# A change to a kernel

A Trainium2 kernel in Tile. Each change is traced through the code before it is run; then its result is given, and at the end why.

## The inputs

From the reference program:

~~~python
D_MODEL = 1024
BATCH = 1
SEQ = 256
DEPTH = 2
HEAD_DIM = 64
NA_HEADS = 8
NA_WIDTH = NA_HEADS * HEAD_DIM
GRID_W = 64
NA_KH_MAX = 8
NA_KW = 16
NA_QCOLS = 16
NA_KCOLS = NA_QCOLS + NA_KW
SW_HEADS = 8
SW_KV_HEADS = 2
SW_GROUP = SW_HEADS // SW_KV_HEADS
SW_WIDTH = SW_HEADS * HEAD_DIM
SW_KV_WIDTH = SW_KV_HEADS * HEAD_DIM
SW_WINDOW = 128
SW_BLOCK = 128
ROT_DIM = HEAD_DIM // 4
ROPE_THETA = 500000.0
OFF_QNA = NA_WIDTH
OFF_KNA = 2 * NA_WIDTH
OFF_VNA = 3 * NA_WIDTH
OFF_QSW = OFF_VNA + SW_WIDTH
OFF_KSW = OFF_QSW + SW_KV_WIDTH
OFF_VSW = OFF_KSW + SW_KV_WIDTH
N_BRANCHES = 2
PROJ_COLS = OFF_VSW + N_BRANCHES * D_MODEL
D_FF_DENSE = 2816
N_EXPERTS = 8
TOP_K = 2
D_FF_EXPERT = 3584
N_DENSE_LAYERS = (DEPTH + 1) // 2
N_MOE_LAYERS = DEPTH // 2
DEEPNORM_ALPHA = (2 * DEPTH) ** 0.25
DEEPNORM_BETA = (8 * DEPTH) ** -0.25
LN_EPS = 1e-5
NEG_INF = -1e30
kernel_name = "hybrid_natten_swa_moe_deepnorm"
~~~

The reference program's inputs, by name, type and shape:

~~~text
x: float32 [1, 256, 1024]
emb_ln_g: float32 [1024]
emb_ln_b: float32 [1024]
w_in: float32 [2, 1024, 4352]
b_gate: float32 [2, 2048]
na_rpb: float32 [2, 8, 15, 31]
sw_sink: float32 [2, 8]
w_branch_na: float32 [2, 512, 1024]
w_branch_sw: float32 [2, 512, 1024]
w_out: float32 [2, 1024, 1024]
ln1_g: float32 [2, 1024]
ln1_b: float32 [2, 1024]
ffn_w_gate: float32 [1, 1024, 2816]
ffn_w_up: float32 [1, 1024, 2816]
ffn_w_down: float32 [1, 2816, 1024]
moe_router: float32 [1, 1024, 8]
moe_w_gate: float32 [1, 8, 1024, 3584]
moe_w_up: float32 [1, 8, 1024, 3584]
moe_w_down: float32 [1, 8, 3584, 1024]
ln2_g: float32 [2, 1024]
ln2_b: float32 [2, 1024]
~~~

## The kernel

This version passes the check below.

~~~python
import math
from contextlib import ExitStack
import numpy as np
import concourse.bass as bass
import concourse.tile as tile
from concourse import mybir
from concourse.bass import ds
from concourse._compat import with_exitstack
F32 = mybir.dt.float32
F32R = mybir.dt.float32r
BF16 = mybir.dt.bfloat16
I32 = mybir.dt.int32
AF = mybir.ActivationFunctionType
OP = mybir.AluOpType
AX = mybir.AxisListType
S, D, DEPTH = 256, 1024, 2
KC = D // 128
HD = 64
NH = 8
GRID_W, NA_KW = 64, 16
PROJ = 4352
FD, FE, NE = 2816, 3584, 8
ALPHA = (2 * DEPTH) ** 0.25
EPS = 1e-5
NEG = -1e30
RPB_R, RPB_C = 15, 31
SLOTS = 128
C_COS, C_SIN, C_SWM, C_NAM, C_TRI, C_IOTA, C_ID, C_J, C_LOW, C_END = np.cumsum(
    [0, 16, 16, 512, 64, 128, 128, 128, 128, 64]).tolist()
def make_consts():
    c = np.zeros((128, C_END), np.float32)
    inv = np.float32(1.0) / (np.float32(500000.0) ** (np.arange(0, 16, 2, dtype=np.float32) / np.float32(16)))
    ang = np.arange(S, dtype=np.float32)[:, None] * inv[None, :].astype(np.float32)
    c[:, C_COS:C_SIN] = np.cos(ang).reshape(2, 128, 8).transpose(1, 0, 2).reshape(128, 16)
    c[:, C_SIN:C_SWM] = np.sin(ang).reshape(2, 128, 8).transpose(1, 0, 2).reshape(128, 16)
    q = np.arange(S)[:, None]
    k = np.arange(S)[None, :]
    m = np.where(np.abs(q - k) <= 128, 0.0, NEG).astype(np.float32)
    c[:, C_SWM:C_NAM] = m.reshape(2, 128, S).transpose(1, 0, 2).reshape(128, 512)
    qc = GRID_W - 1 - np.arange(128)[:, None] % GRID_W
    kc = np.arange(GRID_W)[None, :]
    st = np.clip(qc - NA_KW // 2, 0, GRID_W - NA_KW)
    c[:, C_NAM:C_TRI] = np.where((kc >= st) & (kc < st + NA_KW), 0.0, NEG)
    p = np.arange(128)
    c[:, C_TRI:C_IOTA] = (p[:, None] < p[None, :])
    c[:, C_IOTA:C_ID] = p[None, :] + 1
    c[:, C_ID:C_J] = np.eye(128)
    c[p, C_J + p + 63 - 2 * (p % 64)] = 1.0
    c[:, C_LOW:C_END] = (np.arange(8)[None, :] < np.arange(8)[:, None]).reshape(1, 64)
    return c
@with_exitstack
def tile_encoder(ctx: ExitStack, tc: tile.TileContext, x_in, emb_g, emb_b, w_in, b_gate, na_rpb, sw_sink,
                 w_bna, w_bsw, w_out, ln1_g, ln1_b, ffn_g, ffn_u, ffn_d, router, moe_g, moe_u, moe_d,
                 ln2_g, ln2_b, pcol_in, consts_in, out):
    nc = tc.nc
    pe, act, dve, pool = nc.tensor, nc.scalar, nc.vector, nc.gpsimd
    cp = ctx.enter_context(tc.tile_pool(name="consts", bufs=1))
    wp = ctx.enter_context(tc.tile_pool(name="weights", bufs=4))
    xp = ctx.enter_context(tc.tile_pool(name="xres", bufs=1))
    sp = ctx.enter_context(tc.tile_pool(name="small", bufs=4))
    pp = ctx.enter_context(tc.tile_pool(name="psum", bufs=4, space=bass.MemoryType.PSUM))
    def mm_bank():
        return pp.tile([128, 512], F32, tag="mm", name="mm")
    def acc_bank(i):
        return pp.tile([128, 512], F32, tag=f"a{i}", name=f"a{i}", bufs=1)
    flip = [0]
    def tr_bank():
        flip[0] ^= 1
        return acc_bank(2 + flip[0])
    def y_bank():
        flip[0] ^= 1
        return acc_bank(flip[0])
    xt = xp.tile([128, 2, D], F32, name="x")
    xsrc = x_in[0].rearrange("(t p) d -> p t d", p=128)
    nc.sync.dma_start(xt[:, 0], xsrc[:, 0])
    act.dma_start(xt[:, 1], xsrc[:, 1])
    cst = cp.tile([128, C_END], F32, name="cst")
    nc.sync.dma_start(cst, consts_in)
    pcol = cp.tile([128, 96], F32, name="pcol")
    act.dma_start(pcol, pcol_in)
    ident = cst[:, C_ID:C_J]
    rev = cst[:, C_J:C_LOW]
    tri = cst[:, C_TRI:C_IOTA]
    iota = cst[:, C_IOTA:C_ID]
    low = cst[:, C_LOW:C_END].rearrange("p (e f) -> p e f", e=NE)
    cos = cst[:, C_COS:C_SIN].rearrange("p (t f) -> p t f", t=2)
    sin = cst[:, C_SIN:C_SWM].rearrange("p (t f) -> p t f", t=2)
    swm = cst[:, C_SWM:C_NAM].rearrange("p (t k) -> p t k", t=2)
    nam = cst[:, C_NAM:C_TRI]
    sinks = cp.tile([128, DEPTH, NH], F32, name="sinks")
    pool.dma_start(sinks, sw_sink.rearrange("l h -> (l h)").partition_broadcast(128))
    revr = cp.tile([128, 128], F32R, name="revr")
    dve.tensor_copy(revr, rev)
    eps = cp.tile([128, 1], F32, name="eps")
    dve.memset(eps, EPS)
    hold = []
    def hold_back(n, a, v):
        hold[:] = [n, a.ins, v.ins]
    splitters = []
    extra = []
    turn = [0]
    only_extra = [None]
    def raw_tile(room=None):
        turn[0] += 1
        if room or (room is None and len(extra) > 1 and turn[0] % 8 < 4):
            return extra[0].tile([128, 2048], F32, tag="xraw", name="xraw")
        return wp.tile([128, 2048], F32, tag="raw", name="raw")
    def load_w(src, a, b):
        raw = raw_tile(only_extra[0])[:, :a * b].rearrange("p (a b) -> p a b", a=a)
        nc.sync.dma_start(raw, src)
        hi = wp.tile([128, 2048], F32R, tag="hi", name="hi")[:, :a * b].rearrange("p (a b) -> p a b", a=a)
        lo = wp.tile([128, 2048], F32R, tag="lo", name="lo")[:, :a * b].rearrange("p (a b) -> p a b", a=a)
        behind, after = hold and hold[0] <= 0, hold[1:]
        if hold:
            hold[0] -= 1
            if hold[0] < -8:
                hold.clear()
        with ExitStack() as es:
            if behind:
                es.enter_context(tc.issue_after(after[0]))
            act.activation(hi, raw, AF.Copy)
        with ExitStack() as es:
            if behind:
                es.enter_context(tc.issue_after(after[1]))
            (splitters.pop() if splitters else dve).tensor_sub(lo, raw, hi)
        return hi, lo
    def mm3(o, lh, ll, rh, rl, first, last):
        pe.matmul(o, lh, rh, start=first, stop=False)
        pe.matmul(o, lh, rl, start=False, stop=False)
        pe.matmul(o, ll, rh, start=False, stop=last)
    sq = []
    def ln_stats(v):
        st = sp.tile([128, 2, 6], F32, name="bnst")
        mv = sp.tile([128, 2], F32, name="bnmv")
        rs = sp.tile([128, 1], F32, name="bnrs")
        for i in range(2):
            dve.bn_stats(st[:, i], v[:, i * 512:(i + 1) * 512])
        dve.bn_aggr(mv, st)
        sq[:] = [act.activation(rs, mv[:, 1:2], AF.Sqrt, bias=eps)]
        dve.reciprocal(rs, rs)
        return mv[:, 0:1], rs
    def ln_norm(v):
        mean, rs = ln_stats(v)
        return sq[0], dve.tensor_scalar(v, v, mean, rs, op0=OP.subtract, op1=OP.mult)
    def bcast(v):
        g = xp.tile([128, D], F32, tag="gb", name="gb", bufs=1)
        pool.dma_start(g, v.partition_broadcast(128))
        return g
    def ln_apply(x, gsrc, bsrc, eng):
        g = bcast(gsrc)
        for t in range(2):
            eng.tensor_mul(x[:, t], x[:, t], g)
        b = bcast(bsrc)
        for t in range(2):
            eng.tensor_add(x[:, t], x[:, t], b)
    def ln_col(ln, c):
        return pcol[:, ln * 16 + c:ln * 16 + c + 1], pcol[:, ln * 16 + 8 + c:ln * 16 + 9 + c]
    def to_xT(x, ln, full=None):
        if full is None:
            hi = xp.tile([128, KC, S], F32R, tag="xTh", name="xTh")
            lo = xp.tile([128, KC, S], F32R, tag="xTl", name="xTl")
        for c2 in range(KC // 2):
            ps = mm_bank().rearrange("p (c s) -> p c s", c=2)
            for t in range(2):
                for i in range(2):
                    c = 2 * c2 + i
                    pe.transpose(ps[:, i, t * 128:(t + 1) * 128], x[:, t, c * 128:(c + 1) * 128], ident)
            if full is not None:
                f = full[:, 2 * c2:2 * c2 + 2]
            else:
                f = sp.tile([128, 2, S], F32, tag="xTf", name="xTf", bufs=2)
            for i in range(2):
                c = 2 * c2 + i
                g, b = ln_col(ln, c)
                if full is not None and i:
                    dve.tensor_scalar(f[:, i], ps[:, i], g, b, op0=OP.mult, op1=OP.add)
                else:
                    a = act.activation(f[:, i], ps[:, i], AF.Identity, bias=b, scale=g)
            if full is None:
                dve.tensor_copy(hi[:, 2 * c2:2 * c2 + 2], f)
                v = dve.tensor_sub(lo[:, 2 * c2:2 * c2 + 2], f, hi[:, 2 * c2:2 * c2 + 2])
        if full is None:
            hold_back(2, a, v)
            return hi, lo
    def residual(x, accs):
        for t in range(2):
            for n in range(2):
                sl = x[:, t, n * 512:(n + 1) * 512]
                dve.scalar_tensor_tensor(sl, sl, ALPHA, accs[2 * t + n], op0=OP.mult, op1=OP.add)
            a, v = ln_norm(x[:, t])
        hold_back(2, a, v)
    def mixer(l, xh, xl, x, mp, close_attention):
        ap = open_pool("att%d" % l, 1, "right")
        win = w_in[l].rearrange("(c p) n -> p c n", p=128)
        def proj_x(c0, n, evict):
            pss = [mm_bank() for _ in range(2)]
            for kh in range(2):
                wh, wl = load_w(win[:, kh * 4:kh * 4 + 4, c0:c0 + n], 4, n)
                for t in range(2):
                    for k in range(4):
                        c = kh * 4 + k
                        tk = slice(t * 128, (t + 1) * 128)
                        mm3(pss[t][:, :n], xh[:, c, tk], xl[:, c, tk], wh[:, k], wl[:, k], c == 0, c == 7)
            for t in range(2):
                evict(t, pss[t][:, :n])
        def proj_w(c0, evict):
            wh, wl = load_w(win[:, :, c0:c0 + 256], 8, 256)
            ps = mm_bank().rearrange("p (m s) -> p m s", m=2)
            for m in range(2):
                for c in range(KC):
                    cs = slice(m * 128, (m + 1) * 128)
                    mm3(ps[:, m], wh[:, c, cs], wl[:, c, cs], xh[:, c], xl[:, c], c == 0, c == 7)
            evict(ps)
        qksw = ap.tile([128, 2, 10, HD], F32, tag="qksw", name="qksw")
        vsw = ap.tile([128, 2, 2, HD], F32, name="vsw")
        vna = ap.tile([128, 2, NH, HD], F32, name="vna")
        qkT = ap.tile([128, 2, 4, S], F32, tag="qkT", name="qkT")
        qsT = ap.tile([128, 4, S], F32, name="qsT")
        ksT = ap.tile([128, 2, S], F32, name="ksT")
        gl = mp.tile([128, 16, S], F32, name="gl")
        def ev_kv(t, ps):
            act.activation(qksw[:, t, 8:10].rearrange("p h d -> p (h d)"), ps[:, :128], AF.Copy)
            act.activation(vsw[:, t].rearrange("p h d -> p (h d)"), ps[:, 128:256], AF.Copy)
        def ev_q(t, ps):
            act.activation(qksw[:, t, 0:8].rearrange("p h d -> p (h d)"), ps, AF.Copy, scale=0.125)
        proj_x(2048, 256, ev_kv)
        proj_x(1536, 512, ev_q)
        x1, x2 = qksw[:, :, :, 0:8], qksw[:, :, :, 8:16]
        cb = cos[:, :, None, :].to_broadcast([128, 2, 10, 8])
        sb = sin[:, :, None, :].to_broadcast([128, 2, 10, 8])
        rope = ap.tile([128, 3, 2, 10, 8], F32, tag="pt", name="rope", bufs=2)
        ra, rb, rc = (rope[:, i] for i in range(3))
        dve.tensor_mul(ra, x1, cb)
        dve.tensor_mul(rb, x2, sb)
        dve.tensor_mul(rc, x1, sb)
        dve.tensor_sub(x1, ra, rb)
        dve.tensor_mul(ra, x2, cb)
        dve.tensor_add(x2, ra, rc)
        kdup = ap.tile([128, 2, 2, 2, HD], F32, tag="pt", name="kdup", bufs=2)
        for i in range(2):
            dve.tensor_copy(kdup[:, :, :, i], qksw[:, :, 8:10])
        for c2 in range(3):
            ps = tr_bank().rearrange("p (c s) -> p c s", c=2)
            for i in range(2):
                for t in range(2):
                    ts = slice(t * 128, (t + 1) * 128)
                    src = qksw[:, t, 4 * c2 + 2 * i:4 * c2 + 2 * i + 2] if c2 < 2 else kdup[:, t, i]
                    pe.transpose(ps[:, i, ts], src.rearrange("p h d -> p (h d)"), ident)
            act.activation(qsT[:, 2 * c2:2 * c2 + 2] if c2 < 2 else ksT, ps, AF.Copy)
        def attend(c, qT, kT, v, sc, add, sink):
            nm = sp.tile([128, 4], F32, name="nm")
            src = []
            if add is None:
                nbh = ap.tile([128, 2, 2, S], F32R, tag="qksw", name="nbh")
            for i in range(2):
                pr = slice(i * 64, (i + 1) * 64)
                ps = mm_bank().rearrange("p (t s) -> p t s", t=2)
                if add is None:
                    nbl = sp.tile([128, 2, S], F32R, tag="xTf", name="nbl", bufs=2)
                    act.activation(nbh[:, i], sc[:, i], AF.Copy)
                    dve.tensor_sub(nbl, sc[:, i], nbh[:, i])
                    pe.matmul(ps, revr, nbh[:, i], start=True, stop=False)
                    pe.matmul(ps, revr, nbl, start=False, stop=False)
                for qt in range(2):
                    pe.matmul(ps[:, qt], qT[pr, qt * 128:(qt + 1) * 128], kT[pr], start=add is not None,
                              stop=add is not None or qt == 1)
                if add is None:
                    dve.reduce_max(nm[:, 2 * i:2 * i + 2], ps, axis=AX.X)
                    src += [ps[:, 0], ps[:, 1]]
                else:
                    dve.tensor_add(sc[:, i], ps, add)
            sc4 = sc.rearrange("p i t s -> p (i t) s")
            den = sp.tile([128, 4], F32, name="den")
            rec = sp.tile([128, 4], F32, name="rec")
            if add is not None:
                src = [sc4[:, j] for j in range(4)]
                dve.reduce_max(nm, sc4, axis=AX.X)
            if sink is not None:
                sk = sink.to_broadcast([128, 2, 2])
                dve.tensor_tensor(nm.rearrange("p (i t) -> p i t", i=2), nm.rearrange("p (i t) -> p i t", i=2), sk,
                                  op=OP.max)
            dve.tensor_scalar(nm, nm, -1.0, None, op0=OP.mult)
            for j in range(4):
                act.activation(sc4[:, j], src[j], AF.Exp, bias=nm[:, j:j + 1], accum_out=den[:, j:j + 1])
            if sink is not None:
                es = sp.tile([128, 4], F32, name="es")
                dve.tensor_tensor(es.rearrange("p (i t) -> p i t", i=2), nm.rearrange("p (i t) -> p i t", i=2), sk,
                                  op=OP.add)
                act.activation(es, es, AF.Exp)
                dve.tensor_add(den, den, es)
            dve.reciprocal(rec, den)
            dve.tensor_mul(sc4, sc4, rec[:, :, None].to_broadcast([128, 4, S]))
            yb = y_bank()[:, :S]
            pts = []
            for i in range(2):
                ps = tr_bank().rearrange("p (k s) -> p k s", k=2)
                for kc in range(2):
                    for qt in range(2):
                        pe.transpose(ps[:, kc, qt * 128:(qt + 1) * 128], sc[:, i, qt, kc * 128:(kc + 1) * 128], ident)
                pt = ap.tile([128, 2, S], F32, tag="pt", name="pt", bufs=2)
                act.activation(pt, ps, AF.Copy)
                pts.append(pt)
            for kc in range(2):
                for i in range(2):
                    pe.matmul(yb[i * 64:(i + 1) * 64], v(kc, i), pts[i][:, kc], start=kc == 0, stop=kc == 1)
            return yb
        def split_y(yb, yh, yl):
            act.activation(yh, yb, AF.Copy)
            dve.tensor_sub(yl, yb, yh)
        swh = mp.tile([128, 4, S], F32R, name="swh")
        swl = mp.tile([128, 4, S], F32R, name="swl")
        nah = mp.tile([128, 4, S], F32R, name="nah")
        nal = mp.tile([128, 4, S], F32R, name="nal")
        def sw_pair(c):
            sc = ap.tile([128, 2, 2, S], F32, tag="sc", name="sc", bufs=3)
            yb = attend(c, qsT[:, c], ksT[:, c // 2], lambda kc, i: vsw[:, kc, c // 2], sc, swm,
                        sinks[:, l, 2 * c:2 * c + 2, None])
            split_y(yb, swh[:, c], swl[:, c])
        def na_bias(c):
            sc = ap.tile([128, 2, 2, S], F32, tag="sc", name="nb", bufs=3)
            for qt in range(2):
                for r in range(2):
                    for i in range(2):
                        off = ((l * NH + 2 * c + i) * RPB_R + 7 - 2 * qt - r) * RPB_C + 15 - 63
                        src = bass.AP(tensor=na_rpb.tensor, offset=na_rpb.offset + off,
                                      ap=[[1, 64], [RPB_C, 4], [1, 64]])
                        pool.dma_start(sc[r * 64:(r + 1) * 64, i, qt].rearrange("p (k c) -> p k c", k=4), src)
            v = sc.rearrange("p i t (k c) -> p (i t k) c", k=4)
            pool.tensor_add(v, v, nam[:, None, :].to_broadcast([128, 16, 64]))
            return sc
        def na_pair(c, sc):
            yb = attend(c, qkT[:, 0, c], qkT[:, 1, c], lambda kc, i: vna[:, kc, 2 * c + i], sc, None, None)
            split_y(yb, nah[:, c], nal[:, c])
        nbs = {0: na_bias(0), 1: na_bias(1)}
        def ev_vna(t, ps):
            act.activation(vna[:, t].rearrange("p h d -> p (h d)"), ps, AF.Copy)
        sw_pair(0)
        proj_x(1024, 512, ev_vna)
        for c in range(4):
            if c:
                sw_pair(c)
            proj_w(c * 256, lambda ps, c=c: act.activation(
                qkT[:, c // 2, 2 * (c % 2):2 * (c % 2) + 2], ps, AF.Copy, scale=0.125 if c < 2 else 1.0))
        for j in range(8):
            if j % 2 == 0:
                c = j // 2
                na_pair(c, nbs.pop(c))
                if c < 2:
                    nbs[c + 2] = na_bias(c + 2)
            def ev_gate(ps, j=j):
                for m in range(2):
                    act.activation(gl[:, 2 * j + m], ps[:, m], AF.Identity,
                                   bias=pcol[:, 64 + l * 16 + 2 * j + m:65 + l * 16 + 2 * j + m])
            proj_w(2304 + j * 256, ev_gate)
        close_attention(ap)
        for i in range(2):
            sl = gl[:, 8 * i:8 * i + 8]
            act.activation(sl, sl, AF.Sigmoid)
        gl2 = gl.rearrange("p (b m) s -> p b m s", b=2)
        mh = xp.tile([128, KC, S], F32R, tag="xTh", name="mh")
        ml = xp.tile([128, KC, S], F32R, tag="xTl", name="ml")
        for n in range(2):
            ws = [load_w(wb[l].rearrange("(c p) n -> p c n", p=128)[:, :, n * 512:(n + 1) * 512], 4, 512)
                  for wb in (w_bna, w_bsw)]
            for mi in range(4):
                m = n * 4 + mi
                cs = slice(mi * 128, (mi + 1) * 128)
                ps = mm_bank().rearrange("p (b s) -> p b s", b=2)
                for b, (yh, yl) in enumerate(((nah, nal), (swh, swl))):
                    wh, wl = ws[b]
                    for c in range(4):
                        mm3(ps[:, b], wh[:, c, cs], wl[:, c, cs], yh[:, c], yl[:, c], c == 0, c == 3)
                tm = sp.tile([128, 2, S], F32, tag="xTf", name="tm", bufs=2)
                dve.tensor_mul(tm, ps, gl2[:, :, m])
                dve.tensor_add(tm[:, 0], tm[:, 0], tm[:, 1])
                act.activation(mh[:, m], tm[:, 0], AF.Copy)
                dve.tensor_sub(ml[:, m], tm[:, 0], mh[:, m])
        wo = w_out[l].rearrange("(c p) n -> p c n", p=128)
        wos = [[load_w(wo[:, kh * 4:kh * 4 + 4, n * 512:(n + 1) * 512], 4, 512) for kh in range(2)] for n in range(2)]
        accs = [acc_bank(i) for i in range(4)]
        for t in range(2):
            tk = slice(t * 128, (t + 1) * 128)
            for n in range(2):
                for c in range(KC):
                    wh, wl = wos[n][c // 4]
                    mm3(accs[2 * t + n], mh[:, c, tk], ml[:, c, tk], wh[:, c % 4], wl[:, c % 4], c == 0, c == 7)
        residual(x, accs)
    pools = {}
    def open_pool(name, bufs, side):
        es = ExitStack()
        p = es.enter_context(tc.tile_pool(name=name, bufs=bufs, side=side, reuse_waits="tile"))
        pools[name] = es
        return p
    def dense_ffn(x, xh, xl, fp):
        wg = ffn_g[0].rearrange("(c p) n -> p c n", p=128)
        wu = ffn_u[0].rearrange("(c p) n -> p c n", p=128)
        wd = ffn_d[0].rearrange("(c p) n -> p c n", p=128)
        accs = [acc_bank(i) for i in range(4)]
        NJ = FD // 256
        for j in range(NJ):
            gh, gl = load_w(wg[:, :, j * 256:(j + 1) * 256], 8, 256)
            uh, ul = load_w(wu[:, :, j * 256:(j + 1) * 256], 8, 256)
            hh = fp.tile([128, 2, S], F32R, name="hh", bufs=3)
            hl = fp.tile([128, 2, S], F32R, name="hl", bufs=3)
            for m in range(2):
                cs = slice(m * 128, (m + 1) * 128)
                ps = mm_bank().rearrange("p (b s) -> p b s", b=2)
                for b, (wh, wl) in enumerate(((gh, gl), (uh, ul))):
                    for c in range(KC):
                        mm3(ps[:, b], wh[:, c, cs], wl[:, c, cs], xh[:, c], xl[:, c], c == 0, c == 7)
                h = fp.tile([128, S], F32, name="h", bufs=3)
                act.activation(h, ps[:, 0], AF.Silu)
                dve.tensor_mul(h, h, ps[:, 1])
                act.activation(hh[:, m], h, AF.Copy)
                dve.tensor_sub(hl[:, m], h, hh[:, m])
            dh, dl = load_w(wd[:, 2 * j:2 * j + 2], 2, 1024)
            for t in range(2):
                tk = slice(t * 128, (t + 1) * 128)
                for n in range(2):
                    ns = slice(n * 512, (n + 1) * 512)
                    for m in range(2):
                        mm3(accs[2 * t + n], hh[:, m, tk], hl[:, m, tk], dh[:, m, ns], dl[:, m, ns],
                            j == 0 and m == 0, j == NJ - 1 and m == 1)
        residual(x, accs)
    for t in range(2):
        ln_norm(xt[:, t])
    xh, xl = to_xT(xt, 0)
    ln_apply(xt, emb_g, emb_b, pool)
    with tc.tile_pool(name="mix0", bufs=1) as mp:
        mixer(0, xh, xl, xt, mp, lambda ap: pools["att0"].close())
    xh, xl = to_xT(xt, 1)
    ln_apply(xt, ln1_g[0], ln1_b[0], pool)
    with tc.tile_pool(name="ffn0", bufs=1) as fp:
        dense_ffn(xt, xh, xl, fp)
    xh, xl = to_xT(xt, 2)
    ln_apply(xt, ln2_g[0], ln2_b[0], pool)
    def prefetch_room(ap):
        pools["att1"].close()
        extra.append(open_pool("wextra", 4, "right"))
        ctx.push(pools["wextra"])
    with tc.tile_pool(name="mix1", bufs=1, reuse_waits="tile") as mp:
        mixer(1, xh, xl, xt, mp, prefetch_room)
    ep = ctx.enter_context(tc.tile_pool(name="moe", bufs=1, reuse_waits="tile"))
    wr = ep.tile([128, KC, 32], F32, name="wr")
    pool.memset(wr, 0.0)
    pool.dma_start(wr[:, :, 0:NE], router[0].rearrange("(c p) e -> p c e", p=128))
    ones = ep.tile([128, 128], BF16, name="ones")
    pool.memset(ones, 1.0)
    trib = ep.tile([128, 128], BF16, name="trib")
    pool.tensor_copy(trib, tri)
    xth = ep.tile([128, 2, D], F32R, name="xth")
    xtl = ep.tile([128, 2, D], F32R, name="xtl")
    for t in range(2):
        act.activation(xth[:, t], xt[:, t], AF.Copy)
        pool.tensor_sub(xtl[:, t], xt[:, t], xth[:, t])
    xfull = xp.tile([128, KC, S], F32, tag="xTh", name="xfull")
    to_xT(xt, 3, full=xfull)
    ps = mm_bank()
    for c in range(KC):
        r = slice(32 * (c % 4), 32 * (c % 4) + 32)
        pe.matmul(ps[r, :S], wr[:, c], xfull[:, c], start=c < 4, stop=c >= 4)
    lgT = sp.tile([128, S], F32, tag="xTf", name="lgT", bufs=2)
    dve.tensor_copy(lgT, ps[:, :S])
    ps = tr_bank().rearrange("p (t g e) -> p t g e", t=4, g=4)
    for t in range(2):
        pe.transpose(ps[:, t].rearrange("p g e -> p (g e)"), lgT[:, t * 128:(t + 1) * 128], ident)
    lg = ep.tile([128, 2, NE], F32, name="lg")
    dve.tensor_reduce(lg, ps[:, 0:2, :, 0:NE].rearrange("p t g e -> p t e g"), axis=AX.X, op=OP.add)
    gt = sp.tile([128, 2, NE, NE], F32, tag="xTf", name="gt", bufs=2)
    eq = ep.tile([128, 2, NE, NE], F32, name="eq")
    this = lg[:, :, :, None].to_broadcast([128, 2, NE, NE])
    other = lg[:, :, None, :].to_broadcast([128, 2, NE, NE])
    dve.tensor_tensor(eq, other, this, op=OP.is_equal)
    dve.tensor_tensor(gt, other, this, op=OP.is_gt)
    dve.tensor_tensor(eq, eq, low[:, None].to_broadcast([128, 2, NE, NE]), op=OP.mult)
    dve.tensor_add(gt, gt, eq)
    rank = ep.tile([128, 2, NE], F32, name="rank")
    dve.tensor_reduce(rank, gt, axis=AX.X, op=OP.add)
    Ab = ep.tile([128, 2, NE], BF16, name="Ab")
    dve.tensor_scalar(Ab, rank, 1.5, None, op0=OP.is_lt)
    A = ep.tile([128, 2, NE], F32, name="A")
    dve.tensor_scalar(A, rank, 1.5, None, op0=OP.is_lt)
    ps = mm_bank()
    pe.matmul(ps[:, 0:8], trib, Ab[:, 0], start=True, stop=True)
    pe.matmul(ps[:, 8:16], ones, Ab[:, 0], start=True, stop=False)
    pe.matmul(ps[:, 8:16], trib, Ab[:, 1], start=False, stop=True)
    pe.matmul(ps[:, 16:24], ones, Ab[:, 0], start=True, stop=False)
    pe.matmul(ps[:, 16:24], ones, Ab[:, 1], start=False, stop=True)
    pos = ep.tile([128, 2, NE], F32, name="pos")
    dve.scalar_tensor_tensor(pos, ps[:, :16].rearrange("p (t e) -> p t e", t=2), 1.0, A, op0=OP.add, op1=OP.mult)
    cnt_f = ep.tile([128, NE], F32, name="cnt_f")
    hold_act = [act.activation(cnt_f, ps[:, 16:24], AF.Copy)]
    def route_weights():
        oh = [ep.tile([128, 2, NE], F32, name=f"oh{i}") for i in range(2)]
        v = [ep.tile([128, 2], F32, name=f"v{i}") for i in range(2)]
        tmp = ep.tile([128, 2, NE], F32, name="rt_tmp")
        for i in range(2):
            dve.tensor_scalar(oh[i], rank, float(i), None, op0=OP.is_equal)
            dve.tensor_mul(tmp, oh[i], lg)
            dve.reduce_sum(v[i], tmp, axis=AX.X)
        w1 = ep.tile([128, 2], F32, name="w1")
        e2 = v[1]
        dve.tensor_sub(e2, v[1], v[0])
        with tc.issue_after(hold_act[1].ins):
            act.activation(e2, e2, AF.Exp)
        dve.tensor_scalar(w1, e2, 1.0, None, op0=OP.add)
        dve.reciprocal(w1, w1)
        dve.tensor_mul(e2, e2, w1)
        comb = ep.tile([128, 2, NE], F32, name="comb")
        dve.tensor_mul(comb, oh[0], w1[:, :, None].to_broadcast([128, 2, NE]))
        dve.tensor_mul(tmp, oh[1], e2[:, :, None].to_broadcast([128, 2, NE]))
        dve.tensor_add(comb, comb, tmp)
        cmax = ep.tile([128, 1], F32, name="cmax")
        dve.reduce_max(cmax, cnt_f, axis=AX.X)
        cmi = ep.tile([128, 1], I32, name="cmi")
        dve.tensor_copy(cmi, cmax)
        return comb, cmi
    def gather(S_sel, n):
        gh = xp.tile([128, KC, 256], F32R, tag="xTh", name="geh")[:, :, :n]
        gl = xp.tile([128, KC, 256], F32R, tag="xTl", name="gel")[:, :, :n]
        for c2 in range(KC // 2):
            cs = slice(2 * c2, 2 * c2 + 2)
            ps = mm_bank().rearrange("p (c s) -> p c s", c=2)[:, :, :n]
            f = sp.tile([128, 2, S], F32, tag="xTf", name="gef", bufs=2)[:, :, :n]
            for i in range(2):
                c = 2 * c2 + i
                for k, src in enumerate((xth, xtl)):
                    for t in range(2):
                        pe.matmul(ps[:, i], src[:, t, c * 128:(c + 1) * 128], S_sel[:, t], start=k + t == 0,
                                  stop=k + t == 2)
                g, b = ln_col(3, c)
                a = act.activation(f[:, i], ps[:, i], AF.Identity, bias=b, scale=g)
            dve.tensor_copy(gh[:, cs], f)
            dve.tensor_sub(gl[:, cs], f, gh[:, cs])
        return gh, gl, a
    def select(S_sel, sl, pcols, base):
        for t in range(2):
            if base:
                v = dve.tensor_scalar(S_sel[:, t, sl], iota, float(base), pcols(t), op0=OP.add, op1=OP.is_equal)
            else:
                v = dve.tensor_scalar(S_sel[:, t, sl], iota, pcols(t), None, op0=OP.is_equal)
        return v
    NJ = FE // 512
    def expert_start(S_sel):
        ST = ep.tile([128, S], F32R, name="ST", bufs=2)
        ps = tr_bank()
        for t in range(2):
            pe.transpose(ps[:, t * 128:(t + 1) * 128], S_sel[:, t].bitcast(F32), ident)
        dve.tensor_copy(ST, ps[:, :S])
        return ST
    def gate_up(wg, wu, gh, gl, j):
        pss = []
        for w in (wg, wu):
            ps = mm_bank()
            for kh in range(2):
                wh, wl = load_w(w[:, kh * 4:kh * 4 + 4, j * 512:(j + 1) * 512], 4, 512)
                for k in range(4):
                    c = kh * 4 + k
                    mm3(ps, gh[:, c], gl[:, c], wh[:, k], wl[:, k], c == 0, c == 7)
            pss.append(ps)
        h = ep.tile([128, 512], F32, name="eh", bufs=2)
        act.activation(h, pss[0], AF.Silu)
        dve.tensor_mul(h, h, pss[1])
        return h
    def h_split(h):
        ps = tr_bank()
        for m in range(4):
            pe.transpose(ps[:, m * 128:(m + 1) * 128], h[:, m * 128:(m + 1) * 128], ident)
        hh = ep.tile([128, 512], F32R, tag="ehh", name="ehh", bufs=3)
        hl = ep.tile([128, 512], F32R, tag="ehl", name="ehl", bufs=3)
        act.activation(hh, ps, AF.Copy)
        dve.tensor_sub(hl, ps, hh)
        return hh, hl
    def down(wd, hh, hl, yb, j):
        for dhf in range(2):
            dh, dl = load_w(wd[:, 4 * j + 2 * dhf:4 * j + 2 * dhf + 2], 2, 1024)
            for k in range(2):
                m = 2 * dhf + k
                ms = slice(m * 128, (m + 1) * 128)
                for n in range(2):
                    ns = slice(n * 512, (n + 1) * 512)
                    mm3(yb[n], hh[:, ms], hl[:, ms], dh[:, k, ns], dl[:, k, ns],
                        j == 0 and m == 0, j == NJ - 1 and m == 3)
    def expert_end(ST, yb, ccols):
        ys = []
        for n in range(2):
            yh = ep.tile([128, 512], F32R, tag="ehh", name="yeh", bufs=3)
            yl = ep.tile([128, 512], F32R, tag="ehl", name="yel", bufs=3)
            act.activation(yh, yb[n], AF.Copy)
            dve.tensor_sub(yl, yb[n], yh)
            ys.append((yh, yl))
        for t in range(2):
            tk = slice(t * 128, (t + 1) * 128)
            for n in range(2):
                ns = slice(n * 512, (n + 1) * 512)
                ps = mm_bank()
                pe.matmul(ps, ST[:, tk], ys[n][0], start=True, stop=False)
                pe.matmul(ps, ST[:, tk], ys[n][1], start=False, stop=True)
                dve.scalar_tensor_tensor(xt[:, t, ns], ps, ccols(t), xt[:, t, ns], op0=OP.mult, op1=OP.add)
    mgv = moe_g[0].rearrange("e (c p) n -> p e c n", p=128)
    muv = moe_u[0].rearrange("e (c p) n -> p e c n", p=128)
    mdv = moe_d[0].rearrange("e (c p) n -> p e c n", p=128)
    def pair_start(pi):
        Sp = ep.tile([128, 2, 256], F32R, name="Sp", bufs=2)
        for i in range(2):
            e = 2 * pi + i
            v = select(Sp, slice(i * 128, (i + 1) * 128), lambda t: pos[:, t, e:e + 1], 0)
        gh, gl, a = gather(Sp, 256)
        if pi == 0:
            hold.clear()
            hold_act.append(a)
        return Sp, (gh, gl)
    extra.append(True)
    turn[0] = -1
    splitters[:] = [pool, pool, pool, dve]
    pair = pair_start(0)
    comb, cmi = route_weights()
    ln_apply(xt, ln1_g[1], ln1_b[1], pool)
    for t in range(2):
        pool.tensor_scalar(xt[:, t], xt[:, t], ALPHA, None, op0=OP.mult)
    late = None
    for e in range(NE):
        Sp, (gh, gl) = pair
        hs = slice(e % 2 * 128, e % 2 * 128 + 128)
        for j in range(NJ):
            h = gate_up(mgv[:, e], muv[:, e], gh[:, :, hs], gl[:, :, hs], j)
            if j == NJ - 1 and e % 2 and e + 1 < NE:
                pair = pair_start(e // 2 + 1)
            if late:
                late()
            if j == 0:
                ST = expert_start(Sp[:, :, hs])
                yb = [acc_bank(n) for n in range(2)]
            def late(e=e, j=j, h=h, ST=ST, yb=yb):
                hh, hl = h_split(h)
                down(mdv[:, e], hh, hl, yb, j)
                if j == NJ - 1:
                    expert_end(ST, yb, lambda t: comb[:, t, e:e + 1])
    late()
    gf = bcast(ln2_g[1])
    bf = raw_tile(False)[:, :D]
    pool.dma_start(bf, ln2_b[1].partition_broadcast(128))
    cnt = nc.values_load(cmi[0:1, 0:1], min_val=0, max_val=S)
    with tc.If(cnt > SLOTS):
        only_extra[0] = True
        with tc.For_i(0, NE, 1) as e:
            pe_col = ep.tile([128, 2, 1], F32, name="pe_col")
            ce_col = ep.tile([128, 2, 1], F32, name="ce_col")
            dve.tensor_copy(pe_col, pos[:, :, ds(e, 1)])
            dve.tensor_copy(ce_col, comb[:, :, ds(e, 1)])
            Sp = ep.tile([128, 2, 256], F32R, name="Sp", bufs=2)
            select(Sp, slice(0, 128), lambda t: pe_col[:, t], SLOTS)
            gh, gl, _ = gather(Sp[:, :, 0:128], 128)
            wg, wu, wd = (w[:, ds(e, 1)].rearrange("p e c n -> p (e c) n") for w in (mgv, muv, mdv))
            ST = expert_start(Sp[:, :, 0:128])
            yb = [acc_bank(n) for n in range(2)]
            for j in range(NJ):
                hh, hl = h_split(gate_up(wg, wu, gh, gl, j))
                down(wd, hh, hl, yb, j)
            expert_end(ST, yb, lambda t: ce_col[:, t])
    ov = out[0].rearrange("(t p) d -> p t d", p=128)
    for t in range(2):
        mean, rs = ln_stats(xt[:, t])
        for n in range(2):
            ns = slice(n * 512, (n + 1) * 512)
            v = xt[:, t, ns]
            dve.scalar_tensor_tensor(v, v, mean, gf[:, ns], op0=OP.subtract, op1=OP.mult)
            dve.scalar_tensor_tensor(v, v, rs, bf[:, ns], op0=OP.mult, op1=OP.add)
            nc.sync.dma_start(ov[:, t, ns], v)
_INS = ["x", "emb_ln_g", "emb_ln_b", "w_in", "b_gate", "na_rpb", "sw_sink", "w_branch_na", "w_branch_sw", "w_out",
        "ln1_g", "ln1_b", "ffn_w_gate", "ffn_w_up", "ffn_w_down", "moe_router", "moe_w_gate", "moe_w_up",
        "moe_w_down", "ln2_g", "ln2_b"]
_OUTS = [((1, S, D), "float32")]
def kernel(**inputs):
    import numpy as _np
    import concourse.bacc as _bacc
    import concourse.tile as _tile
    from concourse import mybir as _mybir
    from concourse.bass_utils import run_bass_kernel_spmd as _run
    nc = _bacc.Bacc("TRN2", target_bir_lowering=False, num_devices=1)
    arrays, args = {}, []
    cols = [inputs["emb_ln_g"], inputs["emb_ln_b"]]
    for w, l in (("ln1", 0), ("ln2", 0), ("ln1", 1)):
        cols += [inputs[w + "_g"][l], inputs[w + "_b"][l]]
    cols += [v for v in inputs["b_gate"]]
    laid = {"consts": make_consts(),
            "pcol": _np.ascontiguousarray(_np.concatenate([_np.asarray(v).reshape(-1, 128) for v in cols]).T)}
    for name in _INS + ["pcol", "consts"]:
        a = laid[name] if name in laid else _np.ascontiguousarray(inputs[name])
        arrays[f"in_{name}_dram"] = a
        args.append(nc.dram_tensor(f"in_{name}_dram", a.shape, _mybir.dt.from_np(a.dtype), kind="ExternalInput").ap())
    for i, (shape, dtype) in enumerate(_OUTS):
        dt = _mybir.dt.from_np(_np.dtype(dtype))
        args.append(nc.dram_tensor(f"out_{i}_dram", shape, dt, kind="ExternalOutput").ap())
    with _tile.TileContext(nc) as tc:
        tile_encoder(tc, *args)
    r = _run(nc, [arrays], core_ids=[0])
    return r.results[0]["out_0_dram"]
~~~

## The check

Each version is built for the chip and then run in the instruction-level simulator with its race detector on. The run must end, and the outputs must be finite and agree with the reference within bounds. A version can fail by a data race, a semaphore race, a deadlock, NaN or inf, wrong values, a read of memory that it has not written, or a refusal by the build. The simulator fills memory that was never written with NaN and refuses most reads of bytes that still belong to an earlier tile. Tile gives a tile its slot at its first write; tiles of one tag take their slots in the order in which the code first writes them, while other ready work may be reordered; a deadlock over slots is found when the kernel is built.

## Change 1, to the kernel above

~~~diff
--- before.py
+++ after.py
@@ -252,18 +252,21 @@
             src = []
             if add is None:
                 nbh = ap.tile([128, 2, 2, S], F32R, tag="qksw", name="nbh")
-            for i in range(2):
-                pr = slice(i * 64, (i + 1) * 64)
-                ps = mm_bank().rearrange("p (t s) -> p t s", t=2)
-                if add is None:
+            pss = [mm_bank().rearrange("p (t s) -> p t s", t=2) for _ in range(2)]
+            if add is None:
+                for i in range(2):
                     nbl = sp.tile([128, 2, S], F32R, tag="xTf", name="nbl", bufs=2)
                     act.activation(nbh[:, i], sc[:, i], AF.Copy)
                     dve.tensor_sub(nbl, sc[:, i], nbh[:, i])
-                    pe.matmul(ps, revr, nbh[:, i], start=True, stop=False)
-                    pe.matmul(ps, revr, nbl, start=False, stop=False)
-                for qt in range(2):
-                    pe.matmul(ps[:, qt], qT[pr, qt * 128:(qt + 1) * 128], kT[pr], start=add is not None,
+                    pe.matmul(pss[i], revr, nbh[:, i], start=True, stop=False)
+                    pe.matmul(pss[i], revr, nbl, start=False, stop=False)
+            for qt in range(2):
+                for i in range(2):
+                    pr = slice(i * 64, (i + 1) * 64)
+                    pe.matmul(pss[i][:, qt], qT[pr, qt * 128:(qt + 1) * 128], kT[pr], start=add is not None,
                               stop=add is not None or qt == 1)
+            for i in range(2):
+                ps = pss[i]
                 if add is None:
                     dve.reduce_max(nm[:, 2 * i:2 * i + 2], ps, axis=AX.X)
                     src += [ps[:, 0], ps[:, 1]]
@@ -518,7 +521,7 @@
     def gather(S_sel, n):
         gh = xp.tile([128, KC, 256], F32R, tag="xTh", name="geh")[:, :, :n]
         gl = xp.tile([128, KC, 256], F32R, tag="xTl", name="gel")[:, :, :n]
-        for c2 in range(KC // 2):
+        def step(c2):
             cs = slice(2 * c2, 2 * c2 + 2)
             ps = mm_bank().rearrange("p (c s) -> p c s", c=2)[:, :, :n]
             f = sp.tile([128, 2, S], F32, tag="xTf", name="gef", bufs=2)[:, :, :n]
@@ -532,7 +535,8 @@
                 a = act.activation(f[:, i], ps[:, i], AF.Identity, bias=b, scale=g)
             dve.tensor_copy(gh[:, cs], f)
             dve.tensor_sub(gl[:, cs], f, gh[:, cs])
-        return gh, gl, a
+            return a
+        return gh, gl, [lambda c2=c2: step(c2) for c2 in range(KC // 2)]
     def select(S_sel, sl, pcols, base):
         for t in range(2):
             if base:
@@ -566,12 +570,13 @@
         ps = tr_bank()
         for m in range(4):
             pe.transpose(ps[:, m * 128:(m + 1) * 128], h[:, m * 128:(m + 1) * 128], ident)
-        hh = ep.tile([128, 512], F32R, tag="ehh", name="ehh", bufs=3)
-        hl = ep.tile([128, 512], F32R, tag="ehl", name="ehl", bufs=3)
+        hh = ep.tile([128, 512], F32R, tag="ehh", name="ehh", bufs=2)
+        hl = ep.tile([128, 512], F32R, tag="ehl", name="ehl", bufs=2)
         act.activation(hh, ps, AF.Copy)
         dve.tensor_sub(hl, ps, hh)
         return hh, hl
-    def down(wd, hh, hl, yb, j):
+    def down(wd, hh, hl, yb, j, between=()):
+        between = list(between)
         for dhf in range(2):
             dh, dl = load_w(wd[:, 4 * j + 2 * dhf:4 * j + 2 * dhf + 2], 2, 1024)
             for k in range(2):
@@ -581,21 +586,23 @@
                     ns = slice(n * 512, (n + 1) * 512)
                     mm3(yb[n], hh[:, ms], hl[:, ms], dh[:, k, ns], dl[:, k, ns],
                         j == 0 and m == 0, j == NJ - 1 and m == 3)
-    def expert_end(ST, yb, ccols):
-        ys = []
+                if between:
+                    between.pop(0)()
+    def expert_out(yb):
+        yh = ep.tile([128, 2, 512], F32R, name="yeh")
+        yl = xp.tile([128, 2, 512], F32R, tag="gb", name="yel", bufs=1)
         for n in range(2):
-            yh = ep.tile([128, 512], F32R, tag="ehh", name="yeh", bufs=3)
-            yl = ep.tile([128, 512], F32R, tag="ehl", name="yel", bufs=3)
-            act.activation(yh, yb[n], AF.Copy)
-            dve.tensor_sub(yl, yb[n], yh)
-            ys.append((yh, yl))
+            act.activation(yh[:, n], yb[n], AF.Copy)
+            dve.tensor_sub(yl[:, n], yb[n], yh[:, n])
+        return yh, yl
+    def expert_end(ST, ys, ccols):
         for t in range(2):
             tk = slice(t * 128, (t + 1) * 128)
             for n in range(2):
                 ns = slice(n * 512, (n + 1) * 512)
                 ps = mm_bank()
-                pe.matmul(ps, ST[:, tk], ys[n][0], start=True, stop=False)
-                pe.matmul(ps, ST[:, tk], ys[n][1], start=False, stop=True)
+                pe.matmul(ps, ST[:, tk], ys[0][:, n], start=True, stop=False)
+                pe.matmul(ps, ST[:, tk], ys[1][:, n], start=False, stop=True)
                 dve.scalar_tensor_tensor(xt[:, t, ns], ps, ccols(t), xt[:, t, ns], op0=OP.mult, op1=OP.add)
     mgv = moe_g[0].rearrange("e (c p) n -> p e c n", p=128)
     muv = moe_u[0].rearrange("e (c p) n -> p e c n", p=128)
@@ -605,40 +612,48 @@
         for i in range(2):
             e = 2 * pi + i
             v = select(Sp, slice(i * 128, (i + 1) * 128), lambda t: pos[:, t, e:e + 1], 0)
-        gh, gl, a = gather(Sp, 256)
-        if pi == 0:
-            hold.clear()
-            hold_act.append(a)
-        return Sp, (gh, gl)
+        gh, gl, steps = gather(Sp, 256)
+        return Sp, (gh, gl), steps
     extra.append(True)
     turn[0] = -1
     splitters[:] = [pool, pool, pool, dve]
     pair = pair_start(0)
+    for step in pair[2]:
+        hold_act[1:] = [step()]
+    hold.clear()
     comb, cmi = route_weights()
     ln_apply(xt, ln1_g[1], ln1_b[1], pool)
     for t in range(2):
         pool.tensor_scalar(xt[:, t], xt[:, t], ALPHA, None, op0=OP.mult)
     late = None
+    ends = []
     for e in range(NE):
-        Sp, (gh, gl) = pair
+        Sp, (gh, gl), _ = pair
         hs = slice(e % 2 * 128, e % 2 * 128 + 128)
         for j in range(NJ):
             h = gate_up(mgv[:, e], muv[:, e], gh[:, :, hs], gl[:, :, hs], j)
+            steps = []
             if j == NJ - 1 and e % 2 and e + 1 < NE:
                 pair = pair_start(e // 2 + 1)
+                steps = pair[2]
             if late:
-                late()
+                late(steps)
+            if j == 1 and ends:
+                ends.pop()()
             if j == 0:
                 ST = expert_start(Sp[:, :, hs])
                 yb = [acc_bank(n) for n in range(2)]
-            def late(e=e, j=j, h=h, ST=ST, yb=yb):
+            def late(between, e=e, j=j, h=h, ST=ST, yb=yb):
                 hh, hl = h_split(h)
-                down(mdv[:, e], hh, hl, yb, j)
+                down(mdv[:, e], hh, hl, yb, j, between)
                 if j == NJ - 1:
-                    expert_end(ST, yb, lambda t: comb[:, t, e:e + 1])
-    late()
-    gf = bcast(ln2_g[1])
-    bf = raw_tile(False)[:, :D]
+                    ys = expert_out(yb)
+                    ends.append(lambda: expert_end(ST, ys, lambda t: comb[:, t, e:e + 1]))
+    late([])
+    ends.pop()()
+    gbf = raw_tile(False)
+    gf, bf = gbf[:, :D], gbf[:, D:]
+    pool.dma_start(gf, ln2_g[1].partition_broadcast(128))
     pool.dma_start(bf, ln2_b[1].partition_broadcast(128))
     cnt = nc.values_load(cmi[0:1, 0:1], min_val=0, max_val=S)
     with tc.If(cnt > SLOTS):
@@ -650,14 +665,16 @@
             dve.tensor_copy(ce_col, comb[:, :, ds(e, 1)])
             Sp = ep.tile([128, 2, 256], F32R, name="Sp", bufs=2)
             select(Sp, slice(0, 128), lambda t: pe_col[:, t], SLOTS)
-            gh, gl, _ = gather(Sp[:, :, 0:128], 128)
+            gh, gl, steps = gather(Sp[:, :, 0:128], 128)
+            for step in steps:
+                step()
             wg, wu, wd = (w[:, ds(e, 1)].rearrange("p e c n -> p (e c) n") for w in (mgv, muv, mdv))
             ST = expert_start(Sp[:, :, 0:128])
             yb = [acc_bank(n) for n in range(2)]
             for j in range(NJ):
                 hh, hl = h_split(gate_up(wg, wu, gh, gl, j))
                 down(wd, hh, hl, yb, j)
-            expert_end(ST, yb, lambda t: ce_col[:, t])
+            expert_end(ST, expert_out(yb), lambda t: ce_col[:, t])
     ov = out[0].rearrange("(t p) d -> p t d", p=128)
     for t in range(2):
         mean, rs = ln_stats(xt[:, t])
~~~

### Trace

1. Hunks in order.
- `attend`: two `mm` banks taken up front as `pss`. The bias matmuls for both i come first, then score matmuls in order qt outer, i inner, then the reductions or mask adds.
- `gather`: the c2 body becomes `step(c2)`, and four lambdas are returned. Tags are `xTh`, `xTl`, `mm`, `xTf`.
- `h_split`: `ehh`/`ehl` go from 3 buffers to 2.
- `down`: pops one callable after each (dhf, k).
- `expert_end` splits into `expert_out` (new `yeh` in `ep`, `yel` in `xp` under tag `gb`) and a delayed `expert_end`.
- Main loop: `steps`, `ends`, and a `late` with a new first parameter.
- Tail: `gf` and `bf` become halves of one raw tile.
- Overflow loop: runs the steps and calls `expert_out`.

2. `attend`, bias branch. `mm` has 4 buffers and `pss` holds 2. First writes are `pe.matmul(pss[0], revr, nbh[:, 0], start=True...)`, then pss[1], which is allocation order. Each is [128, 2, 256] F32, 2048 bytes, one full bank. `start=True` sets bits on all 512 columns of its own bank. The `nbl` matmul adds, then the trips run (qt0,i0), (qt0,i1), (qt1,i0), (qt1,i1) with `start=False`. Could one group's start clear another's bits? Only one start occurs per bank, and the two groups sit in different banks, so every later matmul adds.

3. `attend`, mask branch. Each matmul has start and stop true. The qt=1 start clears the bits of the bank, but the Trainium skill's PSUM page says only bits are cleared, so the qt=0 columns keep their data. Nothing accumulates on them afterwards.

4. Do the newly adjacent matmuls from row groups 0-63 and 64-127 collide? Under the PSUM page, the danger is different row tiles in one bank × quadrant. Here i=0 goes only to `pss[0]` and i=1 only to `pss[1]`, separate tiles and so separate banks. Within one bank, the sole narrow row tile is always the same. The earlier bias matmuls in that bank use all 128 rows, so they share row groups with it; matmuls start and complete in program order.

5. The rest of `attend`. `nbl` has 2 buffers and both i tiles may be live; each is consumed by its own matmul before any third is required. `nbh` is written in halves and read in halves. `ps = pss[i]` precedes `reduce_max`, `src` and the mask add, so each name resolves. `src` holds both banks until Exp. Two `mm` slots remain, and no further `mm` tile is requested before Exp.

6. `gather`. `return a` is at the body level of `step`, after `for i` and after the two DVE writes, so both channels are processed. `c2=c2` binds 0, 1, 2, 3. `n`, `gh`, `gl` and `S_sel` are per-call locals. The slices cover chunks 0-1, 2-3, 4-5, 6-7.

7. Are all steps run before use? For pair 0, `for step in pair[2]` runs all four, leaving `hold_act[1]` as the last activation, the same one `route_weights` formerly used. `hold.clear()` still comes before the next `load_w`. For later pairs, at e=1, j=6 `late(steps)` runs `down` for j=5. It has dhf 0,1 × k 0,1 = 4 pops, matching 4 steps. The next `gate_up` (e=2, j=0) is emitted afterwards. Trips e=3 and e=5 are the same; e=7 is excluded by `e + 1 < NE`. No chunk is left unwritten.

8. Can the single `xTh` slot cycle? New `gh` is first written in step 0. Readers of old `gh` end with `gate_up` of e=1, j=6, emitted before `late`. That `gate_up` depends on loads and the old gather only. Step PSUM tiles come from `mm`, after the two `gate_up` banks whose readers (Silu, multiply) are already emitted. `yb` is in a0/a1, so step starts do not clear its bits. There is no cycle.

9. `Sp` has 2 buffers. Pair 2's `Sp` takes pair 0's slot, whose last read is `expert_start` at e=1, j=0. That was emitted long before e=3, j=6.

10. `hh`/`hl` with 2 buffers: each `late` splits once and `down` consumes it in the same call. A third split waits on the `down` two back, which waits on nothing newer.

11. Delayed end. For e=0, `late` of j=6 runs at e=1, j=0: `down`, `expert_out` (reads a0, a1), append. Then `ST` and `yb` for e=1 are made; their writes follow. At e=1, j=1, `late` of j=0 runs `down` into new a0/a1, then `ends.pop()()`. Default arguments freeze e and `ST`, and `ys` is local to that call, so the inner lambda uses comb column 0. `ST` has 2 buffers: e=0 and e=1 are live, and e=2's comes at e=2, j=0, after the pop. At the finish, `late([])` appends e=7's end and it is popped at once.

12. `yeh` and `yel`, one slot each. e=1's versions are written at e=2, j=0; e=0's readers were emitted at e=1, j=1. Does tag `gb` clash? `ln_apply(xt, ln1_g[1], ...)` uses it earlier, with its Pool readers emitted before the first `expert_out`. Size is 2·512·4 = 4096 bytes, equal to 1024·4. Both halves are written for n=0,1 before the matmul reads them. Dtypes are F32R for `ST`, `yh` and `yl`; engines ACT and DVE read PSUM and write SBUF, which is legal.

13. Space in `ep`: removed 2 × 2048 = 4096 bytes; added `yeh` 4096. Net 0. `xp` is unchanged.

14. Would the overflow loop destroy `gf`? It was in `gb`, which the loop's `yel` now writes. But `gf, bf = gbf[:, :D], gbf[:, D:]` lie in a `wp` raw tile, columns 0-1023 and 1024-2047, each filled by its DMA. Inside the loop `only_extra[0] = True` sends raw loads to `extra[0]`, so that slot is not requested again. The final reads of `gf[:, ns]` and `bf[:, ns]` see written bytes.

15. Overflow loop: all four steps run before `gate_up`. `gh` is 128 columns wide, and `expert_end(ST, expert_out(yb), ...)` matches the signatures. `down` without `between` uses an empty tuple.

16. Weighing: no failing line was found. The riskiest new access is `yel` in the one-slot `gb` across the delayed end. It is closed by the pop at j == 1, before the next `expert_out`, and by moving `gf` out of `gb`. Second is the gather interleaved in `down`, closed by the four-to-four count. The forecast is a pass.

Verdict before the run: it passes the check (chance of passing: 91 in 100).

### Result

The version passed the check.

## Why change 1 passed

A near version deadlocked:

~~~text
DeadlockException: Deadlock detected!
Tile yel_13866 (needed by I-12926, BassTileConditionalBlock from kernel.py::658) is waiting for a slot of tag 'gb' of pool 'xres' (bufs=1); all of that tag's slots are held by gb_12908.
If the tiles on a line above must be live at the same time, raise bufs= for their tag or give some of them another tag.
  line 711, in kernel: with _tile.TileContext(nc) as tc:
~~~

From that version to this one:

~~~diff
--- before.py
+++ after.py
@@ -652,6 +652,7 @@
     late([])
     ends.pop()()
-    gf = bcast(ln2_g[1])
-    bf = raw_tile(False)[:, :D]
+    gbf = raw_tile(False)
+    gf, bf = gbf[:, :D], gbf[:, D:]
+    pool.dma_start(gf, ln2_g[1].partition_broadcast(128))
     pool.dma_start(bf, ln2_b[1].partition_broadcast(128))
     cnt = nc.values_load(cmi[0:1, 0:1], min_val=0, max_val=S)
~~~

The easiest place to break is tag `gb`, which has `bufs=1`. The change gives it a new user inside the `tc.If` body: `expert_out` writes `yel` there.

In the near version `gf = bcast(ln2_g[1])` stood before the `If`, so `gf` held that slot. Its last reads, `gf[:, ns]` in the output loop, come after the `If`. The conditional is scheduled as one unit and needs the slot for `yel`, while the slot is freed only by reads written after it.

The message says this: `yel_13866`, needed by the conditional block I-12926, waits for tag `gb`, held by `gb_12908`. That this tile is `gf` follows from the differing lines.

Here `gbf = raw_tile(False)` with `gf, bf = gbf[:, :D], gbf[:, D:]` puts both vectors in a single 2048-column raw tile of `wp`. `only_extra[0] = True` sends the block's weight loads to the extra pool, so nothing in the block requests that tag of `wp`. The deciding rule, that a slot stays held until all its tile's readers are done, comes from the message and the code.

The trace in hindsight. The forecast was right. Step 14 decided it by finding `gf` outside `gb` and loop loads kept off its slot. Its question was whether the loop would "destroy `gf`"; the near version's message shows that the hazard was a slot deadlock found at build, with nothing overwritten. Recounted and standing: 4 pops for 4 steps, 4096 bytes removed and 4096 added in `ep`, 4096 bytes for `yel`. The pass settles, for the checker, the reordered matmuls, the delayed `expert_end` and the interleaved gather. Whether the run's data entered the overflow branch is not shown; the chip was not run.

To carry over. When a new tile joins a one-slot tag inside a conditional block, check whether a tile of that tag, written before the block, is still read after it.
